# A change to a kernel

A Trainium2 kernel in Tile. Each change is traced through the code before it is run; then its result is given, and at the end why.

## The inputs

From the reference program:

~~~python
D_MODEL = 1024
BATCH = 1
SEQ = 512
DEPTH = 2
GRID_W = 64
CTX_LEN = 256
HEAD_DIM = 64
ROPE_BASE = 10000.0
EPS = 1e-6
NEG_INF = -1e30
Q_BLOCK = 128
MLA_HEADS = 8
MLA_NOPE = 64
MLA_ROPE = 32
MLA_V = 64
MLA_Q_RANK = 256
MLA_KV_RANK = 128
MLA_IN = MLA_Q_RANK + MLA_KV_RANK + MLA_ROPE
NA_HEADS = 8
NA_KR_MAX = 8
NA_KC = 16
NA_CB = 16
NA_KB = 2 * NA_KC
SWA_HEADS = 16
SWA_KV_HEADS = 2
SWA_WINDOW = 128
SWA_BLOCK = 128
D_FF = (-(-8 * D_MODEL // 3) + 255) // 256 * 256
EVEN_IN = MLA_IN + 3 * NA_HEADS * HEAD_DIM
EVEN_OUT = MLA_HEADS * MLA_V + NA_HEADS * HEAD_DIM
ODD_IN = (SWA_HEADS + 2 * SWA_KV_HEADS) * HEAD_DIM
ODD_OUT = SWA_HEADS * HEAD_DIM
N_EVEN = (DEPTH + 1) // 2
N_ODD = DEPTH // 2
kernel_name = 'hybrid_mla_natten_swa_dit'
_drawn_inputs = setup_inputs
def setup_inputs(seed: int = 0) -> dict:
    key = jax.random.key(seed)
    ks = jax.random.split(key, 20)
    nrm = jax.random.normal
    f32 = jnp.float32
    return {
        'x': nrm(ks[0], (BATCH, SEQ, D_MODEL), f32),
        'c': nrm(ks[1], (BATCH, D_MODEL), f32),
        'ctx': nrm(ks[2], (BATCH, CTX_LEN, D_MODEL), f32),
        'c_ctx': nrm(ks[3], (D_MODEL,), f32),
        'mod_w': nrm(ks[4], (DEPTH, D_MODEL, 6 * D_MODEL), f32) * (0.5 * D_MODEL ** -0.5),
        'mod_b': nrm(ks[5], (DEPTH, 6 * D_MODEL), f32) * 0.02,
        'even_w_in': nrm(ks[6], (N_EVEN, D_MODEL, EVEN_IN), f32) * D_MODEL ** -0.5,
        'mla_q_norm': 1.0 + 0.02 * nrm(ks[7], (N_EVEN, MLA_Q_RANK), f32),
        'mla_kv_norm': 1.0 + 0.02 * nrm(ks[8], (N_EVEN, MLA_KV_RANK), f32),
        'mla_w_q_up': nrm(ks[9], (N_EVEN, MLA_Q_RANK, MLA_HEADS * (MLA_NOPE + MLA_ROPE)), f32) * MLA_Q_RANK ** -0.5,
        'mla_w_uk': nrm(ks[10], (N_EVEN, MLA_HEADS, MLA_KV_RANK, MLA_NOPE), f32) * MLA_NOPE ** -0.5,
        'mla_w_uv': nrm(ks[11], (N_EVEN, MLA_HEADS, MLA_KV_RANK, MLA_V), f32) * MLA_KV_RANK ** -0.5,
        'na_rel_bias': 0.2 * nrm(ks[12], (N_EVEN, NA_HEADS, 2 * NA_KR_MAX - 1, 2 * NA_KC - 1), f32),
        'even_w_out': nrm(ks[13], (N_EVEN, EVEN_OUT, D_MODEL), f32) * EVEN_OUT ** -0.5,
        'odd_w_in': nrm(ks[14], (N_ODD, D_MODEL, ODD_IN), f32) * D_MODEL ** -0.5,
        'swa_sinks': nrm(ks[15], (N_ODD, SWA_HEADS), f32),
        'odd_w_out': nrm(ks[16], (N_ODD, ODD_OUT, D_MODEL), f32) * ODD_OUT ** -0.5,
        'ffn_w_gate_up': nrm(ks[17], (DEPTH, D_MODEL, 2 * D_FF), f32) * D_MODEL ** -0.5,
        'ffn_w_down': nrm(ks[18], (DEPTH, D_FF, D_MODEL), f32) * D_FF ** -0.5,
        'final_norm': 1.0 + 0.02 * nrm(ks[19], (D_MODEL,), f32),
    }
def setup_inputs(seed=0):
    import zlib
    import numpy as np
    out = dict(_drawn_inputs(seed))
    spreads = {}
    factors = {'mla_q_norm': 8.0,
     'mla_kv_norm': 8.0,
     'na_rel_bias': 8.0,
     'swa_sinks': 28.791,
     'final_norm': 8.108}
    for name, (base, spread) in spreads.items():
        noise = np.random.default_rng([zlib.crc32(name.encode()), seed]).standard_normal(out[name].shape)
        drawn = base * np.exp(spread * noise) if base else spread * noise
        out[name] = jnp.asarray(drawn.astype(out[name].dtype))
    for name, factor in factors.items():
        out[name] = (out[name] * factor).astype(out[name].dtype)
    return out
~~~

## The kernel

This version passes the check below.

~~~python
from collections import deque
from contextlib import ExitStack, contextmanager
import numpy as np
import concourse.bass as bass
from concourse import mybir
from concourse._compat import with_exitstack
F32 = mybir.dt.float32
F32R = mybir.dt.float32r
AF = mybir.ActivationFunctionType
ALU = mybir.AluOpType
AX = mybir.AxisListType
P = 128
D = 1024
KT = D // P
NL = 512
NX = 256
NT = NL + NX
GW = 64
CB = 16
NBLK = 4
EPS = 1e-6
BIG = -1e30
NFF = 22
CHUNKS = ((0, 6), (6, 6), (12, 5), (17, 5))
MLA_SCALE = 96.0 ** -0.5
LOWEST = -3.0e38
LATS = slice(0, NL)
CTXS = slice(NL, NT)
BUFS = dict(b=24, part=4, st=12, wr=3, wh=3, wl=3, p=8, ph=4, pl=4, sm=10, nb=2)
PBUFS = dict(s=3, t=2, o=1, d=2)
LAG = 1
EV = "ldr"
WHEN = 1
QF, Q1, SW0 = 1, 1, 10
NR = "nb"
LATER = 300
PE_MODS = ((0, 1), (0, 4))
SCALES = (1, 1, 1, 1, 0, 0, 0, 0)
KEEP = 1
OUTQ = 1
E0, E1, EF = 1, 1, 0
ORDER = ("q", "q01", "q2k", "nm")
COPY = ("vva", "vva", "vva")
L3 = 50
SCHED = dict(schedule_with_timeline_sim=True)
TURN = ("t", "ttd", "ttd")
LOWER = 50
HB = 0
HF = 0
LOE = {(0, 2, 0): None, (0, 2, 1): 1, (0, 5, 0): None, (0, 5, 1): 1, (1, 2, 0): None, (1, 2, 1): None, (1, 5, 0): None, (1, 5, 1): None}
PATTERN = ("fbsfbsfbsfs",) * 3
BG = ((1, 2, 1, 1, 0), 4, (2, 0), (0, 0))
STEPS = ((6, 10, 8, 10), 3, 4)
HALVES = (slice(0, 256), slice(256, 512))
SWAP8 = [(i // 16) * 16 + (i % 16 + 8) % 16 for i in range(32)]
SWAP16 = [(i + 16) % 32 for i in range(32)]
def span(n):
    return max(0, n - 1), min(NBLK, n + 2)
@with_exitstack
def hybrid_kernel(ctx: ExitStack, tc, I, out):
    nc = tc.nc
    sb = ctx.enter_context(tc.tile_pool(name="sb", bufs=1))
    ps = ctx.enter_context(tc.tile_pool(name="ps", bufs=1, space=bass.MemoryType.PSUM))
    dr = ctx.enter_context(tc.tile_pool(name="dr", bufs=1, space=bass.MemoryType.DRAM))
    count = [0]
    def T(tag, shape, dt=F32):
        count[0] += 1
        return sb.tile(shape, dt, tag=tag, name=f"{tag}_{count[0]}", bufs=BUFS.get(tag, 1))
    def B(dt=F32, tag="b"):
        return T(tag, [P, NT], dt)
    def PS(tag):
        count[0] += 1
        return ps.tile([P, 512], F32, tag=tag, name=f"ps{tag}_{count[0]}", bufs=PBUFS[tag])
    ring = [0]
    def PG():
        ring[0] += 1
        return PS("stsdtsd"[ring[0] % 7])
    def dma(o, i):
        return nc.sync.dma_start(f(o), f(i))
    V, S, G, PE = nc.vector, nc.scalar, nc.gpsimd, nc.tensor
    def f(ap):
        return ap.bitcast(F32) if ap.dtype == F32R else ap
    def const(name, shape, dt=F32):
        t = T(name if dt is F32 else "nb", shape, F32)
        dma(t, I[name])
        if dt is F32:
            return t
        r = T(name + "_r", shape, dt)
        S.copy(r, t)
        return r
    cond_col, pick = T("cond_col", [P, KT, 32]), T("pick", [P, 2])
    dma(cond_col, I["cond_col"])
    dma(pick, I["pick"])
    cond = T("cond", [P, 2, D])
    X = [B() for _ in range(KT)]
    for k in range(KT):
        dma(X[k][:, LATS], I["xc"][k, :, LATS])
    modb = const("modb", [P, 96])
    ident_r = const("ident", [P, P], F32R)
    def load_cond():
        for v in range(2):
            dma(cond[:, v, :], I["cond"][v].partition_broadcast(P))
            S.activation(cond[:, v, :], cond[:, v, :], AF.Silu)
    ident = f(ident_r)
    eps = T("eps", [P, 1])
    V.memset(eps, EPS)
    ones = T("ones", [P, P])
    V.memset(ones, 1.0)
    zeros = T("zeros", [P, 1])
    G.memset(zeros, 0.0)
    S.activation(cond_col, cond_col, AF.Silu)
    MOD = {}
    dense = [True]
    def mods_pe(l, comp, get):
        one = float(comp in (1, 4))
        for v in range(2):
            MOD[l, comp, v] = T(f"mod{l}{comp}{v}", [P, 8])
        for c in range(4):
            o = get()
            for k in range(KT):
                if k % 2 == 0:
                    w = T("st", [P, 512]) if comp == 1 else T(("ph", "pl")[k // 2 % 2], [P, 512])
                    dma(w, I["mod_wp"][PE_MODS.index((l, comp)), c, k // 2])
                g = slice(32 * (k % 4), 32 * (k % 4) + 32)
                PE.matmul(o[g, :NX], cond_col[:, k], w[:, NX * (k % 2) : NX * (k % 2) + NX], start=k < 4, stop=k > 3)
            t, d = T("p", [P, NX]), get()
            S.copy(t, o[:, :NX])
            for m in range(2):
                PE.matmul(d[:, 2 * m : 2 * m + 2], t[:, m * P : (m + 1) * P], pick, start=True, stop=True)
            for v in range(2):
                r = MOD[l, comp, v][:, 2 * c : 2 * c + 2]
                at = l * 48 + comp * 8 + 2 * c
                V.scalar_tensor_tensor(r, d[:, :4].rearrange("p (m x) -> p m x", x=2)[:, :, v], one,
                                       modb[:, at : at + 2], op0=ALU.add, op1=ALU.add)
                for m in range(2):
                    MOD[l, comp, v, 2 * c + m] = r[:, m : m + 1]
            yield
    def mod_tile(l, comp, m, vecs):
        at, ts, one = l * 48 + comp * 8 + m, {}, float(comp in (1, 4))
        for v in vecs:
            if m == 0:
                MOD[l, comp, v] = T(f"mod{l}{comp}{v}", [P, 8])
            ts[v] = MOD[l, comp, v][:, m : m + 1]
        if dense[0]:
            rs, ws = [], []
            for i in range(2):
                w, c = T(("ph", "pl")[i], [P, 512]), slice(512 * i, 512 * i + 512)
                dma(w, I["mod_w"][at, :, c])
                if 0 in vecs:
                    junk = T("p", [P, 512], mybir.dt.bfloat16)
                    V.tensor_tensor_reduce(out=junk, in0=w, in1=cond[:, 0, c], op0=ALU.mult, op1=ALU.add, scale=1.0,
                                           scalar=ts[0] if i else 0.0, accum_out=ts[0])
                ws.append(w)
            if 0 in vecs:
                V.scalar_tensor_tensor(ts[0], ts[0], one, modb[:, at : at + 1], op0=ALU.add, op1=ALU.add)
                MOD[l, comp, 0, m] = ts[0]
                yield
            if 1 in vecs:
                for i, w in enumerate(ws):
                    rs.append(T("part", [P, 1]))
                    G.tensor_tensor(w, w, cond[:, 1, 512 * i : 512 * i + 512], op=ALU.mult)
                    S.activation(w, w, AF.Identity, accum_out=rs[i])
                V.tensor_tensor(ts[1], rs[0], rs[1], op=ALU.add)
                V.scalar_tensor_tensor(ts[1], ts[1], one, modb[:, at : at + 1], op0=ALU.add, op1=ALU.add)
                MOD[l, comp, 1, m] = ts[1]
                yield
            return
        w = T("wr", [P, D])
        dma(w, I["mod_w"][at])
        for v, t in ts.items():
            junk = T("pl", [P, D], mybir.dt.bfloat16)
            V.tensor_tensor_reduce(out=junk, in0=w, in1=cond[:, v, :], op0=ALU.mult, op1=ALU.add, scale=1.0, scalar=0.0,
                                   accum_out=t)
            V.scalar_tensor_tensor(t, t, one, modb[:, at : at + 1], op0=ALU.add, op1=ALU.add)
            MOD[l, comp, v, m] = t
            yield
    def component(l, comp):
        if (l, comp) in PE_MODS:
            yield from mods_pe(l, comp, PG if dense[0] else PQ)
            return
        for m in range(KT):
            yield from mod_tile(l, comp, m, (0, 1))
    def all_mods():
        for comp in (2, 4, 3, 5):
            yield from component(0, comp)
        for comp in (1, 0):
            yield from component(1, comp)
        for comp in (2, 4, 3, 5):
            for m in range(KT):
                yield from mod_tile(1, comp, m, (0,))
    mods = all_mods()
    def bg(n=1):
        for _ in range(n):
            next(mods, None)
    def mod(*which):
        while which not in MOD:
            bg()
        return MOD[which]
    def load_w(src, kt, m, eng=None, tag=None):
        r = T("wr", [P, kt * m])
        dma(r, src)
        h, lo = (B(F32R, tag)[:, : kt * m] if tag else T(x, [P, kt * m], F32R) for x in ("wh", "wl"))
        S.copy(h, r)
        (G if eng else V).tensor_tensor(lo, r, f(h), op=ALU.subtract)
        return tuple(x.rearrange("p (k m) -> p k m", k=kt) for x in (h, lo))
    def mm3(outs, w, mov, first=True, last=True):
        wh, wl = w
        n = len(mov)
        for o, c in outs:
            for k, (mh, ml) in enumerate(mov):
                PE.matmul(o, wh[:, k], mh[:, c], start=first and k == 0, stop=False)
                PE.matmul(o, wh[:, k], ml[:, c], start=False, stop=False)
                PE.matmul(o, wl[:, k], mh[:, c], start=False, stop=last and k == n - 1)
    def banks(cols, get, rows=P):
        return [(get()[:rows, : c.stop - c.start], c) for c in cols]
    def PQ():
        return PS("d")
    outs = [0, None]
    def PO():
        if PBUFS["o"] > 1:
            return PS("o")[:, :NX]
        outs[0] += 1
        return outs[1][:, HALVES[outs[0] % 2]]
    def split(src, eng=None, dst=None):
        p, n = src.shape
        h, lo = dst or (B(F32R), B(F32R))
        S.copy(h[:p, :n], src)
        (eng or V).tensor_tensor(lo[:p, :n], src, f(h[:p, :n]), op=ALU.subtract)
        return h, lo
    def square_sum(acc, src, c, tag="p", eng=None):
        n = c.stop - c.start
        t = B(tag=tag)
        S.activation(t[:, :n], src[:, c], AF.Square)
        if acc is None:
            return t
        (eng or V).tensor_tensor(acc[:, :n], acc[:, :n], t[:, :n], op=ALU.add)
        return acc
    def rstd(acc, nfeat, c, r, get=PQ, tag="p"):
        n = c.stop - c.start
        m, d = n // P, get()
        col, diag = T("sm", [P, 6, 2]), B(tag=tag)
        col = col.rearrange("p a b -> p (a b)")[:, :m]
        for i in range(m):
            PE.matmul(d[:, i : i + 1], acc[:, i * P : (i + 1) * P], ones[:, :1], start=True, stop=True)
        S.activation(col, d[:, :m], AF.Sqrt, bias=eps, scale=1.0 / nfeat)
        V.reciprocal(col, col)
        V.tensor_tensor(diag[:, :n].rearrange("p (a b) -> p a b", b=P), ident.unsqueeze(1).to_broadcast([P, m, P]),
                        col.unsqueeze(2).to_broadcast([P, m, P]), op=ALU.mult)
        for i in range(0, n, 512):
            w = min(512, n - i)
            d = get()
            PE.matmul(d[:, :w], ones, diag[:, i : i + w], start=True, stop=True)
            S.copy(r[:, c.start + i : c.start + i + w], d[:, :w])
    def rms(srcs, c, r, get=PQ, tag="p"):
        acc = None
        for s in srcs:
            acc = square_sum(acc, s, c, tag)
        rstd(acc, P * len(srcs), c, r, get, tag)
    def modulate(dst, src, k, r, l, comp, v, c, eng=None):
        t = B(tag="p")
        h, lo = dst
        sc, sh = mod(l, comp + 1, v, k), mod(l, comp, v, k)
        V.scalar_tensor_tensor(t[:, c], src[:, c], sc, r[:, c], op0=ALU.mult, op1=ALU.mult)
        S.activation(h[:, c], t[:, c], AF.Identity, bias=sh, scale=1.0)
        V.scalar_tensor_tensor(lo[:, c], t[:, c], sh, f(h[:, c]), op0=ALU.add, op1=ALU.subtract)
    class Norm:
        def __init__(self, src, use, eng=None):
            self.src, self.use, self.eng, self.acc, self.r = src, use, eng, None, None
        def add(self, k, c):
            self.acc = square_sum(self.acc if k else None, self.src[k], c, eng=self.eng)
        def rest(self, acc, c, v):
            self.r = self.r or B(tag=NR)
            rstd(acc, D, c, self.r, PG)
            yield
            for k in range(KT):
                self.use(k, self.r, c, v)
                yield
    def modulated(src, l, comp, eng=None):
        res = []
        def use(k, r, c, v):
            if k == len(res):
                res.append((B(F32R), B(F32R)))
            modulate(res[k], src[k], k, r, l, comp, v, c, eng)
        return Norm(src, use, eng), res
    def rope(dst, src, tabs, swap, scale=1.0, tag="b", eng=None):
        p = src.shape[0]
        x, y = B(tag=tag), B(tag=tag)
        S.activation(x[:p, LATS], src, AF.Copy, scale=scale)
        V.stream_shuffle(y[:p, LATS], x[:p, LATS], mask=swap)
        eng = eng or G
        eng.tensor_tensor(x[:p, LATS], x[:p, LATS], tabs[:p, 0, :], op=ALU.mult)
        eng.tensor_tensor(y[:p, LATS], y[:p, LATS], tabs[:p, 1, :], op=ALU.mult)
        eng.tensor_tensor(dst, x[:p, LATS], y[:p, LATS], op=ALU.add)
    def finish_pair(po, dn, nq):
        rc, hl = T("sm", [P, 6, 2]), T("sm", [P, 6, 4], F32R)
        h, lo = (hl.rearrange("p q (s x) -> p q s x", x=2)[:, :nq, :, x] for x in range(2))
        V.reciprocal(rc[:, :nq], dn[:, :nq])
        V.tensor_copy(h, rc[:, :nq])
        V.tensor_tensor(lo, rc[:, :nq], f(h), op=ALU.subtract)
        for q0, n in ((0, 4), (4, 2))[: 1 if nq == 4 else 2]:
            c = slice(q0 * P, (q0 + n) * P)
            d = PS("t")
            for i in range(n):
                PE.matmul(d[:4, i * P : (i + 1) * P], hl[:, q0 + i, :], ident_r, start=True, stop=True)
            rows = T("pl", [P, 512], F32R)
            S.copy(rows[:4, : n * P], d[:4, : n * P])
            d = PS("t")
            PE.matmul(d[:, : n * P], sel, rows[:4, : n * P], start=True, stop=True)
            V.tensor_tensor(po[:, c], po[:, c], d[:, : n * P], op=ALU.mult)
    turns, phase = [0], [0]
    def copy(dst, src):
        turns[1:] = [turns[1] + 1] if turns[1:] else [1]
        if COPY[phase[0]][turns[1] % len(COPY[phase[0]])] == "v":
            V.tensor_copy(dst, src)
        else:
            S.copy(dst, src)
    def turned(blocks):
        n = len(blocks) * P
        turns[0] += 1
        o = PS(TURN[phase[0]][turns[0] % len(TURN[phase[0]])])
        for i, b in enumerate(blocks):
            PE.transpose(o[:, i * P : (i + 1) * P], b, ident)
        t = T(("ph", "pl")[turns[0] % 2], [P, 512])
        copy(t[:, :n], o[:, :n])
        return t
    def units_of(blocks, qtiles):
        units, cur = [], []
        for kt in sorted({kt for _, kt in blocks}, key=lambda kt: (kt < 4, kt)):
            qs = [q for q in qtiles if (q, kt) in blocks]
            if len(cur) + len(qs) > 4:
                units.append(cur)
                cur = []
            cur += [(kt, q) for q in qs]
        return units + [cur]
    def weighted(o, lanes):
        us = [units_of(blocks, qs) for _, blocks, qs in lanes]
        for n in range(len(us[0])):
            parts = [turned([blocks[q, kt] for kt, q in us[i][n]]) for i, (_, blocks, _) in enumerate(lanes)]
            at = 0
            while at < len(us[0][n]):
                for i, (v, _, qs) in enumerate(lanes):
                    kt, q = us[i][n][at]
                    w = sum(1 for x in us[i][n] if x[0] == kt)
                    r = slice(64 * i, 64 * i + 64)
                    c = slice((q - qs[0]) * P, (q - qs[0] + w) * P)
                    first, last = (n, at) == (0, 0), n == len(us[i]) - 1 and at + w == len(us[i][n])
                    PE.matmul(o[r, c], v(kt), parts[i][:, at * P : (at + w) * P], start=first, stop=last)
                at += w
            yield
    def exps(p, c, nm, dn):
        S.activation(p[:, c], p[:, c], AF.Exp, bias=nm, scale=-1.0, accum_out=dn)
    def take(p, c, s, bias, start, nm):
        V.tensor_tensor_reduce(out=p[:, c], in0=s, in1=bias, op0=ALU.add, op1=ALU.min, scale=-1.0, scalar=start,
                               accum_out=nm)
    class Head:
        def __init__(self, side, scores, v, reach, bias, start, sums, mins):
            self.side, self.scores, self.v, self.reach, self.bias, self.start = side, scores, v, reach, bias, start
            self.dn = lambda q: sums[:, q, side : side + 1]
            self.mx = lambda q: mins[:, q, side : side + 1]
    def latent_lane(h, qs, blocks):
        sc = PS("s")
        for i, n in enumerate(qs):
            h.scores(sc[:, i * NX : (i + 1) * NX], n, CTXS)
        for i, n in enumerate(qs):
            a, z = h.reach(n)
            w = (z - a) * P
            s = PS("s")[:, :w]
            h.scores(s, n, slice(a * P, z * P))
            p = B(tag="p")
            take(p, slice(w, w + NX), sc[:, i * NX : (i + 1) * NX], zeros.to_broadcast([P, NX]), h.start, h.mx(n))
            take(p, slice(0, w), s, h.bias(n), h.mx(n), h.mx(n))
            exps(p, slice(0, w + NX), h.mx(n), h.dn(n))
            for j, kt in enumerate([*range(a, z), 4, 5]):
                blocks[n, kt] = p[:, j * P : (j + 1) * P]
            yield True
    def context_lane(h, qs, blocks):
        sc, p = PS("s"), B(tag="p")
        for i, n in enumerate(qs):
            c = slice(i * NX, (i + 1) * NX)
            h.scores(sc[:, c], n, CTXS)
            take(p, c, sc[:, c], zeros.to_broadcast([P, NX]), -LOWEST, h.mx(n))
            exps(p, c, h.mx(n), h.dn(n))
            for j in range(2):
                blocks[n, 4 + j] = p[:, i * NX + j * P : i * NX + (j + 1) * P]
        yield True
    def job(lanes, use, then=None):
        all_blocks = [{} for _ in lanes]
        for (h, qs), blocks in zip(lanes, all_blocks):
            yield from (latent_lane if qs[0] < 4 else context_lane)(h, qs, blocks)
        yield False
        o = PO()
        yield from weighted(o, [(h.v, blocks, qs) for (h, qs), blocks in zip(lanes, all_blocks)])
        use(o)
        if then:
            beside(then)
    def pair_jobs(hs, po, ctx_q, then):
        for qs in (((4, 5),) if ctx_q else ()) + ((0, 1), (2, 3)):
            c = slice(qs[0] * P, qs[0] * P + NX)
            yield job([(h, qs) for h in hs], lambda o, c=c: S.copy(po[:, c], o), then if qs[0] == 2 else None)
    def head_jobs(h, po, then):
        r = slice(64 * h.side, 64 * h.side + 64)
        for qs in ((4,), (5,)), ((0, 1), (2, 3)):
            def use(o, qs=qs):
                for i, x in enumerate(qs):
                    c = slice(x[0] * P, (x[-1] + 1) * P)
                    S.copy(po[r, c], o[64 * i : 64 * i + 64, : c.stop - c.start])
            yield job([(h, x) for x in qs], use, then if qs[0][0] == 0 else None)
    @contextmanager
    def shifted(by):
        tc.cur_priority += by
        yield
        tc.cur_priority -= by
    side_work, lower = deque(), [LOWER]
    def step(n=1):
        for _ in range(n):
            while side_work:
                try:
                    with shifted(lower[0]):
                        next(side_work[0])
                    break
                except StopIteration:
                    side_work.popleft()
    def drain(gen=None):
        while side_work and (gen is None or gen in side_work):
            step()
    rate, len_jobs = [(0, 0)], [1]
    def attend(jobs, lag=LAG):
        todo = deque()
        outs[1] = PS("o") if PBUFS["o"] == 1 else None
        for j in jobs:
            n, units = rate[0]
            bg(int(len_jobs[0] * units) - int((len_jobs[0] - 1) * units))
            len_jobs[0] += 1
            pattern = PATTERN[phase[0]]
            sides, back, front = pattern.count("s"), todo.popleft() if len(todo) >= lag else None, True
            i = 0
            for x in pattern:
                if x == "s":
                    step((i + 1) * n // sides - i * n // sides)
                    i += 1
                elif x == "f":
                    front = front and next(j)
                elif back:
                    back = None if next(back, back) is back else back
            while front:
                front = next(j)
            if back:
                for _ in back:
                    pass
            todo.append(j)
        for j in todo:
            for _ in j:
                pass
    def new_q():
        return [T("st", [P, NT], F32R) for _ in range(2)]
    def new_k():
        return [(T("st", [P, NT], F32R), T("st", [P, NT], F32R)) for _ in range(2)]
    def put_q(ts, scale):
        def use(src, c):
            for side, t in enumerate(ts):
                r, x = slice(64 * side, 64 * side + 64), slice(64 - 64 * side, 128 - 64 * side)
                if scale is None:
                    S.copy(t[r, c], src[r])
                    G.tensor_tensor(t[x, c], src[r], f(t[r, c]), op=ALU.subtract)
                    continue
                S.activation(t[r, c], src[r], AF.Copy, scale=scale)
                V.scalar_tensor_tensor(t[x, c], src[r], scale, f(t[r, c]), op0=ALU.mult, op1=ALU.subtract)
        return use
    def put_k(ks):
        def use(src, c):
            for side, (k1, k2) in enumerate(ks):
                r, x = slice(64 * side, 64 * side + 64), slice(64 - 64 * side, 128 - 64 * side)
                S.copy(k1[r, c], src[r])
                S.copy(k1[x, c], src[r])
                V.tensor_tensor(k2[r, c], src[r], f(k1[r, c]), op=ALU.subtract)
                V.tensor_tensor(k2[x, c], src[r], f(k1[r, c]), op=ALU.subtract)
        return use
    def put(t, rows=P, scale=1.0):
        def use(src, c):
            S.activation(t[:rows, c], src, AF.Copy, scale=scale)
        return use
    def stacked_scores(t1, ks):
        def scores(o, q, keys):
            x = t1[:, q * P : (q + 1) * P]
            PE.matmul(o, x, ks[0][:, keys], start=True, stop=False)
            PE.matmul(o, x, ks[1][:, keys], start=False, stop=True)
        return scores
    r = B(tag="nb")
    rms(X, LATS, r, lambda: PS("t"))
    A = [(B(F32R), B(F32R)) for _ in range(KT)]
    def load_start(k):
        w = T("wr", [P, 768])
        dma(w, I["w_start"][k])
        return split(w, dst=(T("wh", [P, 768], F32R), T("wl", [P, 768], F32R)))
    def three(o, a, b, first, last):
        PE.matmul(o, a[0], b[0], start=first, stop=False)
        PE.matmul(o, a[0], b[1], start=False, stop=False)
        PE.matmul(o, a[1], b[0], start=False, stop=last)
    def start_products(k, c, ov, oqk):
        w = load_start(k)
        wv = [x[:, :512] for x in w]
        for i, o in enumerate(ov):
            tok = slice(c.start + i * P, c.start + (i + 1) * P)
            three(o, [x[:, tok] for x in A[k]], wv, k == 0, k == KT - 1)
        for i, o in enumerate(oqk):
            three(o, [x[:, 512 + i * P : 640 + i * P] for x in w], [x[:, c] for x in A[k]], k == 0, k == KT - 1)
    def project(src, use, cols=(LATS, CTXS), m=P, every=2, eng=None, w=None, get=PQ):
        w = w or load_w(src, KT, m, eng)
        for c in cols:
            o, _ = banks([c], get, m)[0]
            for k in range(KT):
                mm3([(o, c)], (w[0][:, k : k + 1], w[1][:, k : k + 1]), A[k : k + 1], k == 0, k == KT - 1)
                if k % every == every - 1:
                    yield
            use(o, c)
    def put_vs(vs, kt, o):
        for p in range(4):
            copy(vs[p][:, kt * P : (kt + 1) * P], o[:, p * P : (p + 1) * P])
    def keys_of(v, side):
        return lambda kt: v[:, kt * P + 64 * side : kt * P + 64 * side + 64]
    ov = [PS("s"), PS("s"), PS("s"), PS("t")]
    oqk = [PS("d"), PS("d")]
    turn = [0]
    def PM():
        turn[0] += 1
        return PS("ot"[turn[0] % 2])
    scales = mods_pe(0, 1, PM)
    for k in range(KT):
        for _ in range(SCALES[k]):
            next(scales)
        if k == 0:
            load_cond()
        shift = mod_tile(0, 0, k, (0, 1))
        next(shift)
        modulate(A[k], X[k], k, r, 0, 0, 0, LATS)
        if WHEN == 0:
            next(shift)
        if WHEN == 3 and k:
            next(last)
        last = shift
        start_products(k, LATS, ov, oqk)
        if WHEN == 1:
            next(shift)
    if WHEN == 3:
        next(last)
    sel = const("sel", [4, P], F32R)
    VN = [B() for _ in range(4)]
    sets = [(new_q(), new_k()) for _ in range(2)]
    put_q(sets[0][0], 0.125)(oqk[0], LATS)
    put_k(sets[0][1])(oqk[1], LATS)
    for t in range(4):
        put_vs(VN, t, ov[t])
    first = [project(I["w_in0"][1], put_q(sets[1][0], 0.125)), project(I["w_in0"][5], put_k(sets[1][1]))]
    for g in first:
        for _ in range(4):
            next(g)
    tc.cur_priority += LATER
    for k in range(KT):
        dma(X[k][:, CTXS], I["xc"][k, :, CTXS])
    rms(X, CTXS, r, lambda: PS("t"))
    for k in range(KT):
        modulate(A[k], X[k], k, r, 0, 0, 1, CTXS)
    tc.cur_priority -= LATER
    ov = [PS("s"), PS("s")]
    oqk = [PS("s")[:, :NX], PS("t")[:, :NX]]
    for k in range(KT):
        start_products(k, CTXS, ov, oqk)
    put_q(sets[0][0], 0.125)(oqk[0], CTXS)
    put_k(sets[0][1])(oqk[1], CTXS)
    for t in range(2):
        put_vs(VN, 4 + t, ov[t])
    def beside(gen):
        side_work.append(gen)
        return gen
    def nb_tiles(h):
        ts = [T("nb", [P, 640]) for _ in range(2)]
        for i in range(2):
            dma(ts[i], I["nb"][h, i])
        cut = (slice(0, 256), slice(256, 640), slice(0, 384), slice(384, 640))
        return lambda n: ts[n // 2][:, cut[n]]
    def put_rope(t, tabs, swap, rows=P, scale=1.0, tag="b", eng=None):
        def use(src, c):
            if c is LATS:
                rope(t[:rows, c], src, tabs, swap, scale, tag, eng)
            else:
                S.activation(t[:rows, c], src, AF.Copy, scale=scale)
        return use
    def gained(groups):
        d, m = PQ(), NT // P
        n = m * len(groups)
        col = T("sm", [P, 6, 2]).rearrange("p a b -> p (a b)")[:, :n]
        for i, (tiles, _) in enumerate(groups):
            acc = None
            for t in tiles:
                s = B()
                S.activation(s, t, AF.Square, scale=(P * len(tiles)) ** -0.5)
                if acc is not None:
                    V.tensor_tensor(s, s, acc, op=ALU.add)
                acc = s
            for j in range(m):
                PE.matmul(d[:, i * m + j : i * m + j + 1], acc[:, j * P : (j + 1) * P], ones[:, :1], start=True, stop=True)
        S.activation(col, d[:, :n], AF.Sqrt, bias=eps)
        V.reciprocal(col, col)
        yield
        for i, (tiles, g0) in enumerate(groups):
            diag, r = B(), B()
            V.tensor_tensor(diag.rearrange("p (a b) -> p a b", b=P), ident.unsqueeze(1).to_broadcast([P, m, P]),
                            col[:, i * m : i * m + m].unsqueeze(2).to_broadcast([P, m, P]), op=ALU.mult)
            for c in (LATS, CTXS):
                d = PQ()
                PE.matmul(d[:, : c.stop - c.start], ones, diag[:, c], start=True, stop=True)
                S.copy(r[:, c], d[:, : c.stop - c.start])
            res = []
            for j, t in enumerate(tiles):
                V.scalar_tensor_tensor(t, t, gains[:, g0 + j : g0 + j + 1], r, op0=ALU.mult, op1=ALU.mult)
                res.append(split(t, V))
            groups[i] = res
            yield
    rope0 = const("rope0", [P, 2, NL])
    gains = const("mla_gain", [P, 3])
    ON, lat_raw, kr = [], [None] * 3, []
    def na_operands(p):
        sets.append((new_q(), new_k()))
        yield from project(I["w_in0"][p], put_q(sets[p][0], 0.125))
        yield from project(I["w_in0"][p + 4], put_k(sets[p][1]))
    def latent_raw(i):
        lat_raw[i] = B()
        yield from project(I["w_in0"][8 + i], put(lat_raw[i]))
    def finish(po, sums, nq):
        finish_pair(po, sums, nq)
        yield
    def cut(w, a, m):
        return w[0][:, :, a : a + m], w[1][:, :, a : a + m]
    def up(w, mov, use):
        for c in (LATS, CTXS):
            o = banks([c], PQ)
            mm3(o, w, mov)
            use(*o[0])
            yield
    VM, KR, QR, KA, QA, ready = [], [], [], [], ([], []), []
    kn, qn, wu = [], [], {}
    ROPE, NOPE, USED = (slice(64, 96), slice(32, 64)), (slice(0, 64), slice(64, 128)), (slice(0, 96), slice(0, 128))
    def latent_key():
        kr.append(B())
        yield from project(I["w_kr"], put_rope(kr[0], rope0, SWAP8, 32, tag="p"), m=32)
    def latent_norms():
        groups = [(lat_raw[2:], 2), (lat_raw[:2], 0)]
        yield from gained(groups)
        wu["ckv"], wu["cq"] = groups
    def mla_prepare():
        wu["kv"] = load_w(I["w_ukv"], 2, 512, G)
        w = load_w(I["w_qr"], 2, 256, G)
        wu["qn"] = load_w(I["w_qn"], 2, 512, G)
        KR.extend(split(kr[0][:32, :NT], V))
        VM.extend(B() for _ in range(4))
        yield
        yield from pair_ups(0)
        for i in range(2):
            t = B()
            yield from up(cut(w, i * P, P), wu["cq"], put_rope(t, rope0, SWAP8, scale=MLA_SCALE, eng=V if "r" in EV and i == 0 else None))
            QR.append(split(t, V))
            if i == 0:
                ready.append(latent_operands(0))
    def pair_ups(p):
        kn.append(B())
        qn.append(B())
        wk = wu["kv"]
        yield from up(cut((wk[0][:, 0:1], wk[1][:, 0:1]), p * P, P), wu["ckv"], put(kn[p]))
        yield from up(cut(wu["qn"], p * P, P), wu["cq"], put(qn[p], scale=MLA_SCALE))
        for t0, n in ((0, 4), (4, 2)):
            o = PQ()
            for i in range(n):
                tok = slice((t0 + i) * P, (t0 + i + 1) * P)
                three(o[:, i * P : (i + 1) * P], [x[:, tok] for x in wu["ckv"][0]],
                      [x[:, 1, p * P : (p + 1) * P] for x in wk], True, True)
            copy(VM[p][:, t0 * P : (t0 + n) * P], o[:, : n * P])
            yield
    def latent_operands(h):
        p, s = divmod(h, 2)
        r, u = NOPE[s], USED[s]
        rr = slice(32 * (h % 4), 32 * (h % 4) + 32)
        if p < 2:
            if p == 0:
                KA.append([T("st", [P, NT], F32R) for _ in range(2)])
            QA[s].append([T("st", [P, NT], F32R) for _ in range(2)])
            for t in [*(KA[s] if p == 0 else ()), *QA[s][p]] if s else ():
                (V if "z" in EV else G).memset(f(t[:32]), 0.0)
            if p == 0:
                for i in range(2):
                    V.tensor_copy(KA[s][i][ROPE[s]], KR[i][:32])
        (ka, kc), (qa, qb) = KA[s], QA[s][p % 2]
        for x, (hi, lo) in ((kn[p], (ka, kc)), (qn[p], (qa, qb))):
            S.copy(hi[r], x[r])
            (V if "l" in EV and p < 1 else G).tensor_tensor(lo[r], x[r], f(hi[r]), op=ALU.subtract)
        for t, x in zip((qa, qb), QR[h // 4]):
            if "d" in EV:
                dma(t[ROPE[s]], x[rr])
            else:
                G.dma_start(t[ROPE[s]], x[rr])
        def scores(o, q, keys):
            q = slice(q * P, (q + 1) * P)
            PE.matmul(o, qa[u, q], ka[u, keys], start=True, stop=False)
            PE.matmul(o, qb[u, q], ka[u, keys], start=False, stop=False)
            PE.matmul(o, qa[u, q], kc[u, keys], start=False, stop=True)
        return scores
    def na_jobs():
        for p in range(4):
            if p == 3:
                lower[0] = L3
            gs = []
            for x in ORDER[p]:
                if x == "q":
                    gs = [beside(g) for g in (first if p == 0 else (na_operands(p + 1),))]
                else:
                    beside(latent_raw(int(x)) if x in "012" else {"k": latent_key, "n": latent_norms, "m": mla_prepare}[x]())
            rate[0] = STEPS[0][p], BG[0][p]
            po = B()
            sums, mins = T("sm", [P, 6, 2]), T("sm", [P, 6, 2])
            hs = []
            for s in range(2):
                t1, ks = sets[p]
                hs.append(Head(s, stacked_scores(t1[s], ks[s]), keys_of(VN[p], s), span, nb_tiles(2 * p + s), -LOWEST, sums, mins))
            yield from pair_jobs(hs, po, True, finish(po, sums, 6))
            for g in gs:
                drain(g)
            ON.append(po)
    dense[0] = False
    attend(na_jobs())
    drain()
    OM, O, ONE, OME = [], [], V, (V, V, V, V)
    def mla_jobs():
        phase[0], lower[0] = 1, LOWER
        rate[0] = STEPS[1], BG[0][4]
        ready.append(latent_operands(1))
        for h in range(8):
            p, s = divmod(h, 2)
            if s == 0:
                g = beside(pair_ups(p + 1)) if p < 3 else None
                po = B()
                sums, mins = T("sm", [P, 6, 2]), T("sm", [P, 6, 2])
            yield from head_jobs(Head(s, ready[h], keys_of(VM[p], s), lambda n: (0, 4), lambda n: zeros.to_broadcast([P, NL]),
                                      -LOWEST, sums, mins), po, finish(po, sums, 6) if s else None)
            if s == 0 and g:
                drain(g)
            if h < 6:
                ready.append(latent_operands(h + 2))
            if h == 6:
                O.extend(split(o, ONE) for o in ON)
            if s == 1:
                OM.append(po)
    attend(mla_jobs())
    drain()
    dense[0] = True
    H = []
    for k in range(KT):
        t = B()
        dma(t, I["xc"][k])
        H.append(t)
    O += [split(o, OME[i], (B(F32R, "st"), B(F32R, "st"))) for i, o in enumerate(OM)]
    def add_residual(m, o, l, comp, v, c, dst=None):
        g = mod(l, comp, v, m)
        if dst is None or v:
            V.scalar_tensor_tensor((dst or H[m])[:, c], o, g, H[m][:, c], op0=ALU.mult, op1=ALU.add)
            return
        d = dst[:, c].rearrange("p (r n c) -> p n r c", n=4, r=8)
        for n in range(NBLK):
            b = slice(n * P, (n + 1) * P)
            V.scalar_tensor_tensor(d[:, n], o[:, b].rearrange("p (r c) -> p r c", r=8), g,
                                   H[m][:, b].rearrange("p (r c) -> p r c", r=8), op0=ALU.mult, op1=ALU.add)
    def output(src, mov, l, comp, streams, norm, units, dst=None, keep=False):
        rest, kept = iter(()), []
        for i, (c, v) in enumerate(streams):
            for m in range(KT):
                w = kept[m] if keep and i else load_w(src(m), len(mov), P, LOE[l, comp, i], "b" if keep else None)
                if keep and i == 0:
                    kept.append(w)
                o = banks([c], PG)
                mm3(o, w, mov)
                add_residual(m, o[0][0], l, comp, v, c, dst and dst[m])
                norm.add(m, c)
                next(rest, None)
                bg(units[i])
            for _ in rest:
                pass
            rest = norm.rest(norm.acc, c, v)
        for _ in rest:
            pass
    STREAMS0 = ((LATS, 0), (CTXS, 1))
    STREAMS1 = ((HALVES[0], 0), (HALVES[1], 0))
    norm, a = modulated(H, 0, 3)
    output(lambda m: I["w_out0"][m], O, 0, 2, STREAMS0, norm, BG[2])
    def ffn(l, a, streams, new, norm):
        wide = [c for c, _ in streams] if l == 0 else [LATS]
        for ci, (k0, kc) in enumerate(CHUNKS):
            hs = []
            for j in range(k0, k0 + kc):
                cols = [c for c, _ in streams] if j < 2 else wide
                s = B(tag="p")
                dst = [B(F32R, "st") for i in range(2)]
                og = banks(cols, PG)
                mm3(og, load_w(I["w_gu"][l, j, 0], KT, P), a)
                for o, c in og:
                    S.activation(s[:, c], o, AF.Silu)
                ou = banks(cols, PG)
                mm3(ou, load_w(I["w_gu"][l, j, 1], KT, P), a)
                for o, c in ou:
                    V.tensor_tensor(s[:, c], s[:, c], o, op=ALU.mult)
                    S.copy(dst[0][:, c], s[:, c])
                    V.tensor_tensor(dst[1][:, c], s[:, c], f(dst[0][:, c]), op=ALU.subtract)
                hs.append(dst)
                bg(BG[1])
            src = lambda m: I["w_dn"][l, m, :, k0 * P : (k0 + kc) * P]
            if ci < len(CHUNKS) - 1:
                for m in range(KT):
                    o = banks(wide, PG)
                    mm3(o, load_w(src(m), kc, P), hs)
                    for i, (x, c) in enumerate(o):
                        add_residual(m, x, l, 5, i, c)
            else:
                while new is not None and len(new) < KT:
                    new.append(B())
                output(src, hs, l, 5, streams, norm, BG[3], new, KEEP and new is None)
    new = []
    norm, A = modulated(new, 1, 0, G if E0 else None)
    ffn(0, a, STREAMS0, new, norm)
    H = new
    parked = []
    for k in range(KT):
        t = dr.tile([P, NL], F32, name=f"parked{k}")
        dma(t, H[k][:, LATS])
        parked.append(t)
    rope1 = T("rope0", [P, 2, NL])
    dma(rope1, I["rope1"])
    mask = T("nb", [P, 384])
    dma(mask, I["swa_mask"])
    sink_bc = const("sink_bc", [P, 16])
    sink_neg = T("sink_neg", [P, 16])
    V.tensor_scalar(sink_neg, sink_bc, -1.0, None, op0=ALU.mult)
    sets = {}
    def swa_queries(p, every=1, get=PQ):
        q, sets[p] = B(), new_q()
        yield from project(I["w_in1"][p], put_rope(q, rope1, SWAP16, scale=0.125), (LATS,), every=every, get=get)
        put_q(sets[p], None)(q[:, LATS], LATS)
    k32, v32, KS = B(), B(), new_k()
    kv = [load_w(I["w_in1"][8 + i], KT, P) for i in range(2)]
    kv_use = put_rope(k32, rope1, SWAP16), put(v32)
    for i in range(2):
        beside(project(None, kv_use[i], (LATS,), w=kv[i], get=PG))
    if QF:
        beside(swa_queries(0, get=PG))
    drain()
    for i in range(2):
        beside(project(None, kv_use[i], (CTXS,), w=kv[i], get=PG))
    for p in range(QF, Q1):
        beside(swa_queries(p, get=PG))
    drain()
    put_k(KS)(k32, slice(0, NT))
    VS = B()
    for t0, n in ((0, 4), (4, 2)):
        o = PS("t")
        for i in range(n):
            PE.transpose(o[:, i * P : (i + 1) * P], v32[:, (t0 + i) * P : (t0 + i + 1) * P], ident)
        copy(VS[:, t0 * P : (t0 + n) * P], o[:, : n * P])
    def swa_bias(n):
        a, z = span(n)
        return mask[:, (a - n + 1) * P : (z - n + 1) * P]
    OS, O = [], []
    def swa_finish(p, po, sums, mins):
        extra = T("sm", [P, 4, 2])
        for s in range(2):
            S.activation(extra[:, :, s], mins[:, :4, s], AF.Exp, bias=sink_bc[:, 2 * p + s : 2 * p + s + 1], scale=1.0)
        V.tensor_tensor(sums[:, :4], sums[:, :4], extra, op=ALU.add)
        finish_pair(po, sums, 4)
        yield
    def swa_jobs():
        for p in range(8):
            kv = p // 4
            rate[0] = STEPS[2] if p else SW0, 0
            gs = [beside(swa_queries(q)) for q in range(Q1 if p == 0 else p + 2, min(p + 3, 8))]
            po = B()
            sums, mins = T("sm", [P, 6, 2]), T("sm", [P, 6, 2])
            hs = [Head(s, stacked_scores(sets[p][s], KS[kv]), keys_of(VS, kv), span, swa_bias,
                       sink_neg[:, 2 * p + s : 2 * p + s + 1], sums, mins) for s in range(2)]
            yield from pair_jobs(hs, po, False, swa_finish(p, po, sums, mins))
            for g in gs:
                drain(g)
            OS.append(po)
    phase[0] = 2
    rate[0] = STEPS[2], 0
    attend(swa_jobs())
    drain()
    H = []
    for k in range(KT):
        t = B()
        dma(t[:, LATS], parked[k])
        H.append(t)
    O = [split(o[:, LATS], dst=(B(F32R, "st"), B(F32R))) for o in OS]
    norm, a = modulated(H, 1, 3, G if E1 else None)
    output(lambda m: I["w_out1"][m], O, 1, 2, STREAMS1, norm, (0, 0))
    def finished(m, r, c, v):
        o = B(tag="p")
        V.scalar_tensor_tensor(o[:, c], H[m][:, c], fn[:, m : m + 1], r[:, c], op0=ALU.mult, op1=ALU.mult)
        (nc.sync, nc.scalar)[m % 2 if OUTQ else 0].dma_start(out[m, :, c], o[:, c])
    fn = const("final_norm", [P, 8])
    ffn(1, a, STREAMS1, None, Norm(H, finished, G if EF else None))
def _panels(w, m=P):
    k, n = w.shape
    return np.ascontiguousarray(w.reshape(k // P, P, n // m, m).transpose(2, 1, 0, 3)).reshape(n // m, P, -1)
def _rope_table(pos, half, rep):
    inv = (np.float32(10000.0) ** (-np.arange(0, half, 2, dtype=np.float32) / np.float32(half))).astype(np.float32)
    rows = []
    for x in pos:
        ang = inv[:, None] * x.astype(np.float32)[None, :]
        c, s = np.cos(ang), np.sin(ang)
        rows.append(np.stack([np.concatenate([c, c]), np.concatenate([-s, s])], axis=1))
    return np.ascontiguousarray(np.tile(np.concatenate(rows), (rep, 1, 1)).astype(np.float32))
def _arrange(a):
    t = np.arange(NL)
    n, rr, cc = t // 128, (t // CB) % 8, t % CB
    perm = rr * GW + n * CB + cc
    r = {}
    xc = np.concatenate([a["x"][0][perm], a["ctx"][0]], axis=0)
    r["xc"] = xc.T.reshape(KT, P, NT)
    r["cond"] = np.concatenate([a["c"], a["c_ctx"][None]], axis=0)
    r["cond_col"] = np.pad(r["cond"].reshape(2, KT, P).transpose(2, 1, 0), ((0, 0), (0, 0), (0, 30)))
    w = [a["mod_w"][l, :, c * D : c * D + D].reshape(4, 2, P, 4, NX).transpose(3, 0, 2, 1, 4) for l, c in PE_MODS]
    r["mod_wp"] = np.stack(w).reshape(-1, 4, 4, P, 512)
    r["pick"] = np.arange(P)[:, None] % 32 == np.arange(2)
    r["mod_w"] = a["mod_w"].transpose(0, 2, 1).reshape(96, P, D)
    r["modb"] = a["mod_b"].reshape(96, P).T
    w = a["even_w_in"][0]
    mla, na = w[:, :416], w[:, 416:]
    r["w_in0"] = _panels(np.concatenate([na[:, :1024], mla[:, :384]], axis=1))
    r["w_kr"] = _panels(mla[:, 384:], 32)[0]
    r["w_start"] = np.concatenate([na[:, 1024:], na[:, :128], na[:, 512:640]], axis=1).reshape(KT, P, 768)
    qu = a["mla_w_q_up"][0].reshape(256, 8, 96)
    r["w_qn"] = _panels(qu[:, :, :64].reshape(256, 512), 512)[0]
    r["w_qr"] = _panels(qu[:, :, 64:].reshape(256, 256), 256)[0]
    uk = a["mla_w_uk"][0].transpose(1, 0, 2).reshape(P, 512)
    uv = a["mla_w_uv"][0].transpose(1, 0, 2).reshape(P, 512)
    r["w_ukv"] = np.concatenate([uk, uv], axis=1)
    r["mla_gain"] = np.concatenate([a["mla_q_norm"][0].reshape(2, P), a["mla_kv_norm"]], axis=0).T
    r["rope0"] = _rope_table((perm // GW, perm % GW), 16, 4)
    r["rope1"] = _rope_table((t // GW, t % GW), 32, 2)
    bias = np.pad(a["na_rel_bias"][0], ((0, 0), (0, 0), (0, 1)), constant_values=BIG)
    u = np.arange(P)
    ur, uc = u // CB, u % CB
    tiles = []
    for qb in range(NBLK):
        for kb in range(*span(qb)):
            qc, kc = qb * CB + uc[:, None], kb * CB + uc[None, :]
            start = np.clip(qc - 8, 0, GW - 16)
            ok = (kc >= start) & (kc < start + 16)
            tiles.append(bias[:, ur[None, :] - ur[:, None] + 7, np.where(ok, kc - qc + 15, 31)])
    r["nb"] = np.concatenate(tiles, axis=2).reshape(8, P, 2, 640).transpose(0, 2, 1, 3)
    r["w_out0"] = _panels(np.concatenate([a["even_w_out"][0][512:], a["even_w_out"][0][:512]], axis=0))
    gu = a["ffn_w_gate_up"].reshape(2, KT, P, 2, NFF, P)
    r["w_gu"] = gu.transpose(0, 4, 3, 2, 1, 5).reshape(2, NFF, 2, P, 1024)
    dn = a["ffn_w_down"].reshape(2, NFF, P, KT, P)
    r["w_dn"] = dn.transpose(0, 3, 2, 1, 4).reshape(2, KT, P, NFF * P)
    r["w_in1"] = _panels(a["odd_w_in"][0])
    r["w_out1"] = _panels(a["odd_w_out"][0])
    s = a["swa_sinks"][0]
    r["sink_bc"] = np.tile(s[None], (P, 1))
    d = u[:, None] - u[None, :]
    prev, nxt = np.where(d <= 0, 0, BIG), np.where(d >= 0, 0, BIG)
    r["swa_mask"] = np.concatenate([prev, 0 * d, nxt], axis=1)
    r["final_norm"] = a["final_norm"].reshape(8, P).T
    r["ident"] = np.eye(P)
    r["sel"] = (np.arange(4)[:, None] // 2 == u[None, :] // 64).astype(np.float32)
    return {k: np.ascontiguousarray(x, dtype=np.float32) for k, x in r.items()}
_INS = ['x', 'c', 'ctx', 'c_ctx', 'mod_w', 'mod_b', 'even_w_in', 'mla_q_norm', 'mla_kv_norm', 'mla_w_q_up',
        'mla_w_uk', 'mla_w_uv', 'na_rel_bias', 'even_w_out', 'odd_w_in', 'swa_sinks', 'odd_w_out',
        'ffn_w_gate_up', 'ffn_w_down', 'final_norm']
_OUTS = [((1, 512, 1024), 'float32')]
def kernel(**inputs):
    import numpy as _np
    import concourse.bacc as _bacc
    import concourse.tile as _tile
    from concourse import mybir as _mybir
    from concourse.bass_utils import run_bass_kernel_spmd as _run
    nc = _bacc.Bacc("TRN2", target_bir_lowering=False, num_devices=1)
    arrays, args = {}, {}
    for name, a in _arrange({n: _np.asarray(inputs[n]) for n in _INS}).items():
        arrays[f"in_{name}_dram"] = a
        args[name] = nc.dram_tensor(f"in_{name}_dram", a.shape, _mybir.dt.from_np(a.dtype), kind="ExternalInput").ap()
    out = nc.dram_tensor("out_0_dram", (KT, P, NL), F32, kind="ExternalOutput").ap()
    with _tile.TileContext(nc, **SCHED) as tc:
        hybrid_kernel(tc, args, out)
    r = _run(nc, [arrays], core_ids=[0])
    got = r.results[0]["out_0_dram"].reshape(D, NL)
    return _np.ascontiguousarray(got.T)[None]
~~~

## The check

Each version is built for the chip and then run in the instruction-level simulator with its race detector on. The run must end, and the outputs must be finite and agree with the reference within bounds. A version can fail by a data race, a semaphore race, a deadlock, NaN or inf, wrong values, a read of memory that it has not written, or a refusal by the build. The simulator fills memory that was never written with NaN and refuses most reads of bytes that still belong to an earlier tile. Tile gives a tile its slot at its first write; tiles of one tag take their slots in the order in which the code first writes them, while other ready work may be reordered; a deadlock over slots is found when the kernel is built.

## Change 1, to the kernel above

~~~diff
--- before.py
+++ after.py
@@ -27,6 +27,7 @@
 LATS = slice(0, NL)
 CTXS = slice(NL, NT)
 BUFS = dict(b=24, part=4, st=12, wr=3, wh=3, wl=3, p=8, ph=4, pl=4, sm=10, nb=2)
+SIZES = dict(b=3072, st=3072, p=3072, nb=3072, wr=4096, wh=4096, wl=4096, ph=2048, pl=2048, sm=96)
 PBUFS = dict(s=3, t=2, o=1, d=2)
 LAG = 1
 EV = "ldr"
@@ -65,7 +66,14 @@
     count = [0]
     def T(tag, shape, dt=F32):
         count[0] += 1
-        return sb.tile(shape, dt, tag=tag, name=f"{tag}_{count[0]}", bufs=BUFS.get(tag, 1))
+        if tag not in SIZES:
+            return sb.tile(shape, dt, tag=tag, name=f"{tag}_{count[0]}", bufs=1)
+        n = int(np.prod(shape[1:]))
+        t = sb.tile([P, SIZES[tag] // (2 if dt == mybir.dt.bfloat16 else 4)], dt, tag=tag, name=f"{tag}_{count[0]}",
+                    bufs=BUFS[tag])[: shape[0], :n]
+        if len(shape) == 3:
+            t = t.rearrange("p (a b) -> p a b", a=shape[1])
+        return t
     def B(dt=F32, tag="b"):
         return T(tag, [P, NT], dt)
     def PS(tag):
~~~

### Trace

1. The diff has two hunks.
   - Hunk 1 adds `SIZES`, bytes per partition for ten tags: b, st, p, nb, wr, wh, wl, ph, pl, sm.
   - Hunk 2 rewrites `T`. A tag absent from `SIZES` gets `bufs=1` and its own shape. A tag in `SIZES` gets a full-width tile with `BUFS[tag]` slots, cut to `[: shape[0], :n]` and rearranged when the shape has three dims.
   - No semaphore, PSUM tag or loop index is edited.

2. Does any request exceed its fixed width?
   - `B()` takes 768 fp32 = 3072 bytes, which equals b, st, p and nb. `nb_tiles` asks 640 fp32 = 2560, and the mask 384 fp32 = 1536.
   - `load_w` asks kt*m: 8*128 = 1024, 2*512 = 1024, 2*256 = 512, 8*32 = 256, and for `w_dn` 6*128 = 768. 1024 fp32 = 4096 bytes, equal to wr, wh and wl.
   - ph and pl take 512 fp32 = 2048. The bf16 junk `T("pl", [P, D], bfloat16)` gets 2048 // 2 = 1024 elements, exactly D. The bf16 `p` junk gets 1536 elements and uses 512.
   - sm: `[P, 6, 4]` = 24 fp32 = 96 bytes; `[P, 6, 2]` uses 12 of 24.
   No slice is cut short.

3. Are the three-dim views right? For `[P, 6, 2]`, n = 12, and `"p (a b) -> p a b"` with a = 6 gives steps 2 and 1. `rstd` merges it back with `"p a b -> p (a b)"`, which is contiguous. For `hl`, 24 elements become [P, 6, 4], and `"p q (s x) -> p q s x"` splits them as before. Partitions stay in dim 0, as the Trainium skill's SBUF page requires. This closes.

4. Does a slice in place of a whole tile upset a caller? `f(ap)` reads `ap.dtype` and calls `bitcast`; the code already applies it to slices such as `h[:p, :n]`. `const("sel", [4, P], F32R)` takes an `nb` tile cut to 4 rows, and its DMA writes those rows before `S.copy(r, t)` reads them. Unused columns are never read, because every later index lies inside the cut.

5. Does space grow? The old slot size was the maximum of a tag's tiles, and step 2 found those maxima equal to `SIZES`, with the same counts. Nothing grows.

6. Which tags outside `SIZES` had more than one slot? `BUFS` names b, part, st, wr, wh, wl, p, ph, pl, sm, nb. Only `part=4` has no entry in `SIZES`. The old line used `BUFS.get(tag, 1)`, giving 4; the new line gives `bufs=1`. All other unlisted tags already had 1.

7. Can one `part` slot serve its users? They are in the dense branch of `mod_tile`:
   `rs.append(T("part", [P, 1]))`, `S.activation(w, w, AF.Identity, accum_out=rs[i])` for i = 0, 1, then `V.tensor_tensor(ts[1], rs[0], rs[1], op=ALU.add)`.
   - i = 0: `rs[0]` takes the only slot at its accumulator write.
   - i = 1: `rs[1]` is a second tile of the tag, and its first write needs that slot.
   - The slot is freed after the last access to `rs[0]`, which is the `V.tensor_tensor`.
   - That add reads `rs[1]`, so it must follow the activation that is waiting for the slot.
   The cycle is: activation of `rs[1]` → release of `rs[0]` → add → activation of `rs[1]`.

8. Is the branch reached? `dense = [True]` holds at the start. The k loop makes `shift = mod_tile(0, 0, k, (0, 1))`; the first `next(shift)` stops after vector 0. `WHEN = 1`, so the second `next(shift)` runs the `if 1 in vecs` part already at k = 0. A middle trip (k = 3) and k = 7 repeat it. Could reordering help? No: the add truly needs both values, so every order keeps both tiles live at once.

9. Other places: the later dense call of `mod_tile` with vecs `(0,)` uses no `part`. The non-dense branch writes `accum_out=t` directly and uses none either. The fault already occurs in the first k trip, ahead of the attention code.

10. Weighing: the widths, views and space all close. The dropped `part` count leaves two simultaneously live tiles on one slot, certain on every schedule, and a slot deadlock is found when the kernel is built. The forecast is a deadlock at the first `mod_tile` for the context vector, before any simulation.

Verdict before the run: it deadlocks (chance of passing: 3 in 100).

### Result

The version deadlocked.

~~~text
DeadlockException: Deadlock detected!
Tile pl_127_444 (needed by I-445, InstDMACopy from kernel.py::87) is waiting for a slot of tag 'pl' of pool 'sb' (bufs=4); all of that tag's slots are held by pl_100_330, pl_117_399, pl_66_192, pl_83_261.
Tile rope0_2015_10164 (needed by I-10165, InstDMACopy from kernel.py::87) is waiting for a slot of tag 'rope0' of pool 'sb' (bufs=1); all of that tag's slots are held by rope0_239_972.
Tile part_73_228 (needed by I-230, InstActivation from kernel.py::170) is waiting for a slot of tag 'part' of pool 'sb' (bufs=1); all of that tag's slots are held by part_72_225.
Tile ph_135_485 (needed by I-486, InstDMACopy from kernel.py::87) is waiting for a slot of tag 'ph' of pool 'sb' (bufs=4); all of that tag's slots are held by ph_115_395, ph_125_440, ph_81_257, ph_98_326.
Tile nb_246_981 (needed by I-983, InstDMACopy from kernel.py::87) is waiting for a slot of tag 'nb' of pool 'sb' (bufs=2); all of that tag's slots are held by nb_18_97, nb_245_980.
Tile wh_161_590 (needed by I-592, InstTensorCopy from kernel.py::235) is waiting for a slot of tag 'wh' of pool 'sb' (bufs=3); all of that tag's slots are held by wh_131_455, wh_141_500, wh_151_545.
Tile wr_215_808 (needed by I-809, InstDMACopy from kernel.py::87) is waiting for a slot of tag 'wr' of pool 'sb' (bufs=3); all of that tag's slots are held by wr_160_588, wr_183_668, wr_187_699.
If the tiles on a line above must be live at the same time, raise bufs= for their tag or give some of them another tag.
  line 996, in kernel: with _tile.TileContext(nc, **SCHED) as tc:
~~~

## Trying a fix

Steps 6 and 7 found it. The message's `part` line matches: `part_73_228`, needed by activation I-230, waits for the slot (`bufs=1`) held by `part_72_225`. These are `rs[1]` and `rs[0]`. `T` must again honour `part=4` from `BUFS` for tags absent from `SIZES`.

~~~diff
--- before.py
+++ after.py
@@ -68,5 +68,5 @@
         count[0] += 1
         if tag not in SIZES:
-            return sb.tile(shape, dt, tag=tag, name=f"{tag}_{count[0]}", bufs=1)
+            return sb.tile(shape, dt, tag=tag, name=f"{tag}_{count[0]}", bufs=BUFS.get(tag, 1))
         n = int(np.prod(shape[1:]))
         t = sb.tile([P, SIZES[tag] // (2 if dt == mybir.dt.bfloat16 else 4)], dt, tag=tag, name=f"{tag}_{count[0]}",
~~~

With four `part` slots, `rs[0]` and `rs[1]` can both live until the add, so the cycle is gone. The other lines of the message concern tags whose counts did not change, so they should clear with it. Space returns to that of the passing kernel, because the `SIZES` widths equal the old maxima. The remaining risk is the sliced views in simulation, but steps 2 to 4 hold, so a pass is expected. Chance of passing: 95 in 100.

The patched version passed the check.

The pass confirms the cause, and that the widths and views of `SIZES` serve the build and the simulator; the patched version was not run on a chip. The patch cures the fault and keeps the fixed-width path whole. It adds no order, and of the change it takes back only `bufs=1`, which altered the slot count of no tag but `part`. The code shows no other place to mend, since `part` is the one multi-slot tag absent from `SIZES`.

## Why change 1 failed

The deciding rule comes from the stated Tile behaviour: a tile takes its slot at its first write, and the message shows the slot still held while a later tile of the tag waits. Two tiles of one tag that one instruction reads together therefore need two slots, in any order of the work. Before the change `BUFS.get(tag, 1)` protected these lines by giving `part` its four slots.

On a chip. The build stops while the instructions are being ordered, so no program exists and nothing reaches a chip.

The trace in hindsight. Step 7 decided it, after step 6 picked out `part` as the one multi-slot tag missing from `SIZES`.

The list in step 9 is incomplete. After `dense[0] = True`, which follows the attention of layer 0, `component` still runs `mod_tile(l, comp, m, (0, 1))` for components 3 and 5 of layer 0 and components 1 and 0 of layer 1, and each such call takes two `part` tiles again. The first fault is still the one at k = 0, where step 8 puts it.

The pass of the patched version, which keeps the `SIZES` path and the same `SCHED`, settles for the build and the simulator the doubts of steps 2 to 4 about widths and views, and shows that the space of step 5 suffices.

To carry over. When a change rewrites the helper that allocates tiles, compare each tag's slot count before and after, including tags that fall to the default, and check how many tiles of one tag must be live at once, such as two that a single instruction reads together.
